# A change to a kernel

A Trainium2 kernel in raw Bass. Each change is traced through the code before it is run; then its result is given, and at the end why.

## The inputs

From the reference program:

~~~python
D_MODEL = 1024
BATCH = 1
SEQ = 1024
DEPTH = 1
DEC_BATCH = 8
DEC_SEQ = 8
PAST_LEN = 4096
PAGE_SIZE = 128
GLA_HEADS = 4
GLA_DV = D_MODEL // (2 * GLA_HEADS)
GLA_DK = GLA_DV // 2
GLA_GATE_RANK = 16
GLA_GATE_NORMALIZER = 16.0
GLA_CHUNK = 64
DIFF_HEADS = 4
DIFF_DV = D_MODEL // (2 * DIFF_HEADS)
DIFF_DH = DIFF_DV // 2
ROPE_THETA = 10000.0
Q_BLOCK = 128
_FF_RAW = -(-8 * D_MODEL // 3)
D_FF = -(-_FF_RAW // 256) * 256
PLE_DIM = 256
EPS = 1e-6
GLA_WIDTH = GLA_HEADS * GLA_DV
DIFF_WIDTH = DIFF_HEADS * DIFF_DV
MIX_WIDTH = GLA_WIDTH + DIFF_WIDTH
IN_SIZES = (GLA_HEADS * GLA_DK, GLA_HEADS * GLA_DK, GLA_WIDTH, GLA_WIDTH, GLA_GATE_RANK,
            DIFF_HEADS * 2 * DIFF_DH, DIFF_HEADS * 2 * DIFF_DH, DIFF_WIDTH)
IN_WIDTH = sum(IN_SIZES)
kernel_name = 'hybrid_gla_diffattn_step'
F32 = jnp.float32
_drawn_inputs = setup_inputs
def setup_inputs(seed: int = 0) -> dict:
    key = jax.random.key(seed)
    ks = iter(jax.random.split(key, 40))
    n_pages = PAST_LEN // PAGE_SIZE
    n_pool = (DEC_BATCH * n_pages * 5) // 4
    def nrm(shape, scale):
        return jax.random.normal(next(ks), shape, F32) * scale
    def gain(shape):
        return 1.0 + 0.05 * jax.random.normal(next(ks), shape, F32)
    perm = jax.random.permutation(next(ks), n_pool)
    page_table = perm[:DEC_BATCH * n_pages].reshape(DEC_BATCH, n_pages).astype(jnp.int32)
    return {
        'x_prompt': nrm((BATCH, SEQ, D_MODEL), 1.0),
        'x_sample': nrm((DEC_BATCH, DEC_SEQ, D_MODEL), 1.0),
        'p_prompt': nrm((DEPTH, BATCH, SEQ, PLE_DIM), 1.0),
        'p_sample': nrm((DEPTH, DEC_BATCH, DEC_SEQ, PLE_DIM), 1.0),
        'cache_k': nrm((DEPTH, n_pool, PAGE_SIZE, DIFF_HEADS, 2, DIFF_DH), 1.0),
        'cache_v': nrm((DEPTH, n_pool, PAGE_SIZE, DIFF_HEADS, DIFF_DV), 1.0),
        'state_gla': nrm((DEPTH, DEC_BATCH, GLA_HEADS, GLA_DK, GLA_DV), 1.0),
        'page_table': page_table,
        'attn_norm_g': gain((DEPTH, D_MODEL)),
        'w_in': nrm((DEPTH, D_MODEL, IN_WIDTH), D_MODEL ** -0.5),
        'w_gk2': nrm((DEPTH, GLA_GATE_RANK, GLA_HEADS * GLA_DK), GLA_GATE_RANK ** -0.5),
        'b_gk': nrm((DEPTH, GLA_HEADS * GLA_DK), 0.1),
        'q_norm_g': gain((DEPTH, DIFF_DH)),
        'k_norm_g': gain((DEPTH, DIFF_DH)),
        'lam_params': nrm((DEPTH, 4, DIFF_DH), 0.1),
        'gla_norm_g': gain((DEPTH, GLA_DV)),
        'diff_norm_g': gain((DEPTH, DIFF_DV)),
        'w_out': nrm((DEPTH, MIX_WIDTH, D_MODEL), MIX_WIDTH ** -0.5),
        'ffn_norm_g': gain((DEPTH, D_MODEL)),
        'w_ffn_gate': nrm((DEPTH, D_MODEL, D_FF), D_MODEL ** -0.5),
        'w_ffn_up': nrm((DEPTH, D_MODEL, D_FF), D_MODEL ** -0.5),
        'w_ffn_down': nrm((DEPTH, D_FF, D_MODEL), D_FF ** -0.5),
        'ple_norm_g': gain((DEPTH, D_MODEL)),
        'w_ple_gate': nrm((DEPTH, D_MODEL, D_MODEL), D_MODEL ** -0.5),
        'w_ple_proj': nrm((DEPTH, PLE_DIM, D_MODEL), PLE_DIM ** -0.5),
    }
def setup_inputs(seed=0):
    import zlib
    import numpy as np
    out = dict(_drawn_inputs(seed))
    spreads = {}
    factors = {'gla_norm_g': 3.152, 'ple_norm_g': 24.559, 'q_norm_g': 3.163, 'diff_norm_g': 3.203}
    for name, (base, spread) in spreads.items():
        noise = np.random.default_rng([zlib.crc32(name.encode()), seed]).standard_normal(out[name].shape)
        drawn = base * np.exp(spread * noise) if base else spread * noise
        out[name] = __import__('jax').numpy.asarray(drawn.astype(out[name].dtype))
    for name, factor in factors.items():
        out[name] = (out[name] * factor).astype(out[name].dtype)
    return out
~~~

## The kernel

This version passes the check below. Parts that the changes do not touch are left out, as marked.

~~~python
import math
from contextlib import ExitStack
import numpy as np
import concourse.bass as bass
from concourse import mybir
F32 = mybir.dt.float32
F32R = mybir.dt.float32r
I32 = mybir.dt.int32
ALU = mybir.AluOpType
ACT = mybir.ActivationFunctionType
AX = mybir.AxisListType
P = 128
# ... lines 13 to 15 left out
NS = DB * DS
SPAN = 364
T = 3 * SPAN
KT = D // P
# ... lines 20 to 22 left out
FF = 2816
# ... lines 24 to 29 left out
TT = NP // P + 1
# ... lines 31 to 75 left out
    m.raw, _ = m.at("w_raw", O_RAW, [P, 2, KT, P])
    m.whi, _ = m.at("w_hi", O_HL, [P, 3, KT, P], F32R)
    m.wlo, _ = m.at("w_lo", O_HL + 3 * 4096, [P, 3, KT, P], F32R)
# ... lines 79 to 101 left out
def f32(ap):
    return ap.bitcast(F32)
def spans(ap):
    return ap.rearrange("p (c n) -> p c n", n=SPAN)
def product(pe, out, whi, wlo, xhi, xlo, ks, between=()):
# ... lines 107 to 115 left out
def input_projection(nc, io, m, ps, scr, sems):
# ... lines 117 to 124 left out
    x_hi = sems("p1_x_hi")
    w_in = [sems(f"p1_w_in{u}") for u in range(2)]
    w_scaled = sems("p1_w_scaled")
    w_hi = sems("p1_w_hi")
    w_lo = sems("p1_w_lo")
    product_done = sems("p1_product_done")
    evacuated = sems("p1_evacuated")
    filled = sems("p1_filled")
    taken = sems("p1_taken")
# ... lines 134 to 149 left out
    dense, misc = ps["dense"], ps["misc"]
# ... lines 151 to 158 left out
    XT = len(fills)
# ... lines 160 to 200 left out
    with nc.Block() as block:
        @block.sync
        def _(sp):
# ... lines 204 to 210 left out
            def v_dst(t):
                new, smp = (io["new_v_prompt"], io["new_v_sample"]) if t < 4 else (scr["gv_p"], scr["gv_s"])
# ... lines 213 to 411 left out
        def _(pe):
# ... lines 413 to 452 left out
            def v_turn(t, u):
                first, second, third = turn(m.f[:, u], t * 3 + XT, (XT + 3 * u) % 2)
# ... lines 455 to 498 left out
        def _(dve):
# ... lines 500 to 509 left out
            def lo(s, slot):
                dve.wait_ge(w_hi, s + 1)
                dve.tensor_tensor(m.wlo[:, slot], m.raw[:, slot], f32(m.whi[:, slot]), ALU.subtract
                                  ).then_inc(w_lo, 1)
# ... lines 514 to 698 left out
def gla(nc, io, m, ps, scr, sems):
# ... lines 700 to 710 left out
    dense, misc = ps["dense"], ps["misc"]
# ... lines 712 to 1056 left out
NG = NPG // 4
NKV = DB * NG
LAG = NG + 1
# ... lines 1060 to 1069 left out
class Ring:
    SLOTS = 3
    def __init__(self):
# ... lines 1073 to 1079 left out
        for t in range(STEPS):
# ... lines 1081 to 1083 left out
            b, last = divmod(t - LAG - NG, NG)
# ... lines 1085 to 1091 left out
            b, last = divmod(t - NG, NG)
            if last == 0 and 0 <= b < DB:
                use(("new_s", b), "dve")
    def slot(self, key):
        return self.index[key] % self.SLOTS
    def filled(self, key):
# ... lines 1098 to 1112 left out
def attention(nc, io, m, ps, scr, sems):
# ... lines 1114 to 1134 left out
    bank = lambda n: ps["all"][:, n, :]
# ... lines 1136 to 1154 left out
    with nc.Block() as block:
# ... lines 1156 to 1289 left out
        def _(pe):
# ... lines 1291 to 1371 left out
            def turn_p(v):
                pe.wait_ge(d["exp_done"], v + 1)
                emptied(("p", v))
                for p in range(4):
                    ins = pe.transpose(ring_bank(("p", v))[:, p * P:p * P + P], m.pg[:, v % 2, p * P:p * P + P], ident)
                ins.then_inc(d["ring_filled"], 1)
# ... lines 1378 to 1432 left out
        def _(dve):
# ... lines 1434 to 1521 left out
            def take_p(v):
                dve.wait_ge(d["ring_filled"], ring.filled(("p", v)))
# ... lines 1524 to 1534 left out
            def finalize(b):
                dve.wait_ge(d["final"], b * 4 + 3)
                dve.wait_ge(d["pv_done"], NG * b + NG)
                if b:
                    dve.wait_ge(d["ring_filled"], ring.filled(("merge", b - 1)))
# ... lines 1540 to 1571 left out
KH = 4
A11, A12, A21, S3, S2, S1, A22, S4 = range(8)
UNIT_AT = (2, 5, 6, 7, 0, 1, 3, 4)
UNIT_FREE = (2, 4, 5, 7, 8, 9, 10, 11)
B11, B13, X1, B23, B21, X2, X3, X4, B22 = range(9)
PRODUCTS = ((A11, B11, 0, True), (A11, B13, 1, True), (A12, B23, 1, False), (A12, B21, 0, False),
            (A21, B13, 5, True), (A22, B23, 5, False), (S3, X3, 3, True), (S2, X2, 2, True),
            (S1, X1, 4, True), (A22, X4, 6, True), (S4, B22, 7, True))
NPROD, NUNIT, NEV = 11, 8, 9
GATE_TILES = FF // P
DOWN_GROUPS = ((0, 4), (8, 4), (16, 3))
# ... lines 1583 to 1592 stand in the diff
    names = ("w_scaled w_hi w_lo s_added product_done p1_copied evacuated h_added g_scaled u_scaled silu_done z_done z_stored "
             "x_raw x_hi x_lo ss_full rb_ln rb_done new_h_hi new_h_lo new_h_sq new_h_sum")
    s = {n: sems("p6_" + n) for n in names.split()}
    s["w_in"] = [sems(f"p6_w_in{u}") for u in range(2)]
    s["x_in"] = [sems(f"p6_x_in{n}") for n in range(7)]
    s["h_sq"], s["h_sum"] = sems("p5_h_sq"), sems("p5_h_sum")
    return s
def raw_of(m, t, unit):
    k = half_tiles(t)
    u, a = {A11: (0, 0), A12: (0, k), A21: (1, 0), A22: (1, k)}[unit]
    return m.raw[:, u, a:a + k, :]
def unit_source(m, t, unit):
    if unit in (S1, S2, S3, S4):
        return m.sraw[:, (S1, S2, S3, S4).index(unit), 0:half_tiles(t), :]
    return raw_of(m, t, unit)
def wait_raw(eng, s, t, u):
    if t < GATE_TILES:
        eng.wait_ge(s["w_scaled"], 2 * t + u + 1)
    else:
        eng.wait_ge(s["w_in"][u], 16 * (t + 1))
def unit_hi(act, m, s, t, unit):
    if t:
        act.wait_ge(s["product_done"], NPROD * (t - 1) + UNIT_FREE[unit])
    if unit in (S1, S2, S3, S4):
        act.wait_ge(s["s_added"], 4 * t + 1 + (S1, S3, S2, S4).index(unit))
    else:
        wait_raw(act, s, t, 0 if unit in (A11, A12) else 1)
    act.activation(m.uhi[unit][:, 0:half_tiles(t), :], unit_source(m, t, unit), ACT.Copy).then_inc(s["w_hi"], 1)
def unit_lo(dve, m, s, t, unit):
    dve.wait_ge(s["w_hi"], NUNIT * t + unit + 1)
    n = half_tiles(t)
    dve.tensor_tensor(m.ulo[unit][:, 0:n, :], unit_source(m, t, unit), f32(m.uhi[unit][:, 0:n, :]), ALU.subtract
                      ).then_inc(s["w_lo"], 1)
def unit_sums(dve, m, s, t):
    for u in range(2):
        wait_raw(dve, s, t, u)
    if t:
        dve.wait_ge(s["w_lo"], NUNIT * t)
# ... lines 1631 to 1637 left out
def hcols(m, k0, c, n=KH):
    return m.h[:, k0:k0 + n, c * SPAN:c * SPAN + SPAN]
def dense_memory(m):
# ... lines 1641 to 1644 left out
    both, o = m.at("rstd_and_products", O_RB, [P, 2, T])
# ... lines 1646 to 1656 left out
    m.xhi7, m.xlo7, m.xhif, m.xlof = ([parts[name, 0][:, n] for n in range(3)] + [parts[name, 1][:, n] for n in range(6)]
                                      for name in ("hi", "lo", "hi_raw", "lo_raw"))
    m.x_first = parts["hi", 0], parts["lo", 0]
    unit = KH * P * 4
# ... lines 1661 to 1671 left out
    m.hhi, o = m.at("h_hi", second, [P, KT, T], F32R)
    m.hlo, _ = m.at("h_lo", O_XL, [P, KT, T], F32R)
    m.phi, o = m.at("p_hi", O_XH, [P, 2, T], F32R)
    m.plo, o = m.at("p_lo", o, [P, 2, T], F32R)
    m.pwhi, o = m.at("w_proj_hi", o, [P, 2, KT, P], F32R)
    m.pwlo, o = m.at("w_proj_lo", o, [P, 2, KT, P], F32R)
    assert o <= O_XL, o
    o = second + KT * TB + 32
    three, o = m.at("ple_gate_and_y", o, [P, 3, T])
    m.gt, m.gp = three[:, 0], three[:, 1:3]
    m.p_in, _ = m.at("p_in", o, [P, TT, PLE])
    m.ys, o = m.at("y_stage", o, [P, 2, TT, P])
# ... lines 1684 to 1689 stand in the diff
    dve.wait_ge(s["new_h_sq"], n + 1)
    if n == 0:
        dve.tensor_copy(m.acc[:, :], last_squares(m)[0]).then_inc(s["new_h_sum"], 1)
    else:
        dve.wait_ge(s["new_h_sum"], n)
        dve.tensor_tensor(m.acc[:, :], m.acc[:, :], last_squares(m)[n], ALU.add).then_inc(s["new_h_sum"], 1)
# ... lines 1696 to 1704 stand in the diff
        act.wait_ge(s["h_sum"], n + 1 - len(squares))
    act.activation(squares[n % len(squares)], m.h[:, n], ACT.Square).then_inc(s["h_sq"], 1)
def h_sum(eng, m, s, n, squares):
    eng.wait_ge(s["h_sq"], n + 1)
    if n == 0:
        eng.tensor_copy(m.acc[:, :], squares[0]).then_inc(s["h_sum"], 1)
    else:
        eng.wait_ge(s["h_sum"], n)
        eng.tensor_tensor(m.acc[:, :], m.acc[:, :], squares[n % len(squares)], ALU.add).then_inc(s["h_sum"], 1)
def rstd_pe(pe, m, ps, s):
    for q in range(3):
        if q == 2:
            pe.wait_ge(s["rb_ln"], 1)
        pe.matmul(ps["misc"][q % 2][:, 0:SPAN], const(m, "ones"), m.acc[:, q * SPAN:q * SPAN + SPAN],
# ... lines 1719 to 1726 left out
def mixer(nc, io, m, ps, scr, sems):
# ... lines 1728 to 1730 left out
    w_in = [sems(f"p5_w_in{u}") for u in range(2)]
# ... lines 1732 to 1736 left out
    dense, misc = ps["dense"], ps["misc"]
# ... lines 1738 to 1741 left out
    last = m.a_o[0:NS, TT - 1, :]
    last_ss = m.a_ss[0:NS, TT - 1, :]
    def sync(sp):
        sp.wait_ge(os_stored, 16 * H)
        sp.dma_start(last, scr["os"]).then_inc(os_in, 16)
# ... lines 1747 to 1750 left out
        with sp.Fori(0, 3) as i:
            for u in range(2):
                sp.wait_ge(s["w_lo"], 2 * i + (u + 1))
                sp.dma_start(m.raw[:, u], w_dram[:, :, bass.ds(2 * i * P + (2 + u) * P, P)]).then_inc(w_in[u], 16)
        for u, name in enumerate(("w_ffn_gate", "w_ffn_up")):
            sp.wait_ge(s["w_lo"], 7 + u)
            sp.dma_start(m.raw[:, u], io[name].rearrange("o (k p) n -> p (o k) n", p=P)[:, :, 0:P]
                         ).then_inc(ffn_w_in[u], 16)
    def gpsimd(gp):
        def scale(u, gains, done):
            gp.tensor_tensor(m.raw[:, u], m.raw[:, u], gains.unsqueeze(2).broadcast_to([P, KT, P]), ALU.mult
                             ).then_inc(done, 1)
        with gp.Fori(1, 4) as i:
            for u in range(2):
                gp.wait_ge(w_in[u], i * 16 + 16)
# ... lines 1766 to 1769 left out
    def scalar(act):
        def hi(n, u):
            act.wait_ge(s["w_scaled"], n + 1)
            if not (isinstance(n, int) and n < 2):
                act.wait_ge(s["product_done"], n - 1)
            act.activation(m.whi[:, u], m.raw[:, u], ACT.Copy).then_inc(s["w_hi"], 1)
        def o_hi(j):
            w = tokens_of(j)
            act.wait_ge(s["o_turned"], j + 1)
            act.activation(m.xhi[:, 4:8, j * P:j * P + w], misc[j % 2].rearrange("p (h t) -> p h t", t=P)[:, :, 0:w],
                           ACT.Copy).then_inc(s["o_hi"], 1)
        def take_x(first, end):
            for n in range(first, end, 2):
                k, (c0, cn) = x_steps[n][0], CHUNKS[x_steps[n][1]]
                act.wait_ge(s["x_turned"], n + 1)
                act.activation(m.h[:, k, c0:c0 + cn], misc[0][:, 0:cn], ACT.Copy).then_inc(x_taken[0], 1)
        hi(0, 0)
        for h in range(H):
            act.activation(m.xhi[:, h], m.g[:, 4 + h], ACT.Copy).then_inc(s["g_hi"], 1)
# ... lines 1789 to 1799 left out
        hi(2, 0)
        take_x(16, 24)
        hi(3, 1)
        act.wait_ge(s["x_turned"], 24)
# ... lines 1804 to 1809 stand in the diff
                act.activation(m.x_first[0][:, 0:2, n, :], spans(m.h[:, n])[:, 0:3:2, :], ACT.Copy).then_inc(f["x_hi"], 1)
            if n == KH:
                act.wait_ge(f["x_raw"], 1)
                act.activation(m.xhi7[X1], m.xlof[X1], ACT.Copy).then_inc(f["x_hi"], 1)
            if n == KT - 2:
                for unit in (A11, A12, A21, S3):
                    unit_hi(act, m, f, 0, unit)
    def tensor(pe):
# ... lines 1818 to 1846 left out
        def dense_tile(n, u, between=()):
            pe.wait_ge(s["w_lo"], n + 1)
            if not (isinstance(n, int) and n < 2):
                pe.wait_ge(s["evacuated"], n - 1)
            product(pe, dense[u], lambda k: m.whi[:, u, k, :], lambda k: m.wlo[:, u, k, :],
                    lambda k: m.xhi[:, k, :], lambda k: m.xlo[:, k, :], range(KT), between
                    ).then_inc(s["product_done"], 1)
# ... lines 1854 to 1865 left out
    def vector(dve):
        def g_lo(h):
            dve.wait_ge(s["g_hi"], h + 1)
            dve.tensor_tensor(m.xlo[:, h], m.g[:, 4 + h], f32(m.xhi[:, h]), ALU.subtract).then_inc(s["g_lo"], 1)
        def o_lo(j):
            w = tokens_of(j)
            dve.wait_ge(s["o_hi"], j + 1)
            dve.tensor_tensor(m.xlo[:, 4:8, j * P:j * P + w],
                              misc[j % 2].rearrange("p (h t) -> p h t", t=P)[:, :, 0:w],
                              f32(m.xhi[:, 4:8, j * P:j * P + w]), ALU.subtract).then_inc(s["o_lo"], 1)
        def lo(n, u):
            dve.wait_ge(s["w_hi"], n + 1)
            dve.tensor_tensor(m.wlo[:, u], m.raw[:, u], f32(m.whi[:, u]), ALU.subtract).then_inc(s["w_lo"], 1)
# ... lines 1879 to 1884 left out
        dve.tensor_tensor(m.osqs[0:NS, :], last, last, ALU.mult).then_inc(s["o_sq"], 1)
# ... lines 1886 to 1898 left out
        def take_x(first, end):
            for n in range(first, end, 2):
                k, (c0, cn) = x_steps[n][0], CHUNKS[x_steps[n][1]]
                dve.wait_ge(s["x_turned"], n + 1)
                dve.tensor_copy(m.h[:, k, c0:c0 + cn], misc[1][:, 0:cn]).then_inc(x_taken[1], 1)
            dve.wait_ge(x_taken[0], end // 2)
            dve.wait_ge(x_taken[1], end // 2)
        def evac(n):
            dve.wait_ge(s["product_done"], n + 1)
            dve.tensor_tensor(spans(m.h[:, n]), spans(m.h[:, n]), dense[n % 2][:, :, 0:SPAN], ALU.add
                              ).then_inc(s["evacuated"], 1)
        take_x(1, 16)
        evac(0)
        lo(2, 0)
        take_x(17, 24)
        evac(1)
        lo(3, 1)
        h_sum(dve, m, s, 0, two_squares(m))
        def first_lo(n):
            dve.wait_ge(f["x_hi"], n + 1)
            dve.tensor_tensor(m.x_first[1][:, 0:2, n, :], spans(m.h[:, n])[:, 0:3:2, :],
                              f32(m.x_first[0][:, 0:2, n, :]), ALU.subtract).then_inc(f["x_lo"], 1)
        first_lo(0)
        first_lo(1)
        for n in range(2, KT):
# ... lines 1924 to 1930 stand in the diff
                dve.wait_ge(s["evacuated"], KH)
                dve.tensor_tensor(m.xlof[X1], hcols(m, 0, 1), hcols(m, 0, 0), ALU.subtract).then_inc(f["x_raw"], 1)
            if n == KH:
                dve.wait_ge(f["x_hi"], KH + 1)
                dve.tensor_tensor(m.xlo7[X1], m.xlof[X1], f32(m.xhi7[X1]), ALU.subtract).then_inc(f["x_lo"], 1)
            if n == KT - 2:
# ... lines 1937 to 1947 stand in the diff
    columns = [io[n].rearrange("o (k p) n -> p (o k) n", p=P) for n in ("w_ffn_gate", "w_ffn_up")]
    w_down = io["w_ffn_down"].rearrange("o (f p) n -> p (o f) n", p=P)
    w_ple = io["w_ple_gate"].rearrange("o (k p) n -> p (o k) n", p=P)
    z_dram = scr["z"].rearrange("f p t -> p f t")
    last = TILES - 1
# ... lines 1953 to 1955 left out
    def x_hi_count(e, slot):
        return X_HI_FIRST + 9 * e + X_HI_B[slot]
    def x_lo_count(e, slot):
        return X_HI_FIRST + 9 * e + X_LO_B[slot]
    def pair_of(t):
        i = DOWN_TILES[t - GATE_TILES][1]
        return 2 * i, 2 * i + 1
    def sync(sp):
        def load(t, u):
            sp.wait_ge(s["s_added"], 4 * t)
            sp.wait_ge(s["w_lo"], NUNIT * (t - 1) + (A12 if u == 0 else A22) + 1)
            if t < GATE_TILES:
                sp.dma_start(m.raw[:, u], columns[u][:, :, t * P:t * P + P]).then_inc(w_in[u], 16)
            elif t < TILES:
# ... lines 1970 to 1972 left out
                sp.dma_start(m.raw[:, u, 0:2 * k, :], w_down[:, f0:f0 + 2 * k, c:c + P]).then_inc(w_in[u], 16)
            else:
                sp.dma_start(m.raw[:, u], w_ple[:, :, u * P:u * P + P]).then_inc(ple_w_in[u], 16)
# ... lines 1976 to 1978 left out
        def load_x(n, dst, t, free, half, c):
            f0, k = DOWN_GROUPS[epoch(t + 1)]
            sp.wait_ge(s["product_done"], NPROD * t + free)
# ... lines 1982 to 1985 left out
        for t in range(TILES):
            new = t in before_group
# ... lines 1988 to 2005 left out
    def gpsimd(gp):
        for t in range(1, GATE_TILES):
            for u in range(2):
                gp.wait_ge(w_in[u], 16 * (t + 1))
                gp.tensor_tensor(m.raw[:, u], m.raw[:, u], gain(m, "ffn").unsqueeze(2).broadcast_to([P, KT, P]),
                                 ALU.mult).then_inc(s["w_scaled"], 1)
        for u in range(2):
            gp.wait_ge(ple_w_in[u], 16)
            gp.tensor_tensor(m.raw[:, u], m.raw[:, u], gain(m, "ple").unsqueeze(2).broadcast_to([P, KT, P]),
                             ALU.mult).then_inc(ple_w_scaled, 1)
    def scalar(act):
        def x_hi(slot, source, n=KH):
            act.activation(m.xhi7[slot][:, 0:n, :], source, ACT.Copy).then_inc(s["x_hi"], 1)
        def x_hi_sum(slot, raw):
            act.wait_ge(s["x_raw"], raw)
            x_hi(slot, m.xlof[slot])
        def z_hi(t, slot):
            e, k = epoch(t), half_tiles(t)
            n = {B11: 0, B21: 1, B13: 3, B23: 5, B22: 6}.get(slot)
            if n is not None:
                act.wait_ge(x_in[n], 16 * (e + 1))
            raw = {B13: 1, B21: 3, X3: 1, X2: 2, X1: 3, X4: 4}.get(slot)
            if raw is not None:
                act.wait_ge(s["x_raw"], X_RAW_FIRST + 4 * e + raw)
            x_hi(slot, m.xlof[slot][:, 0:k, :], k)
        def copy_p1(t):
            act.wait_ge(s["product_done"], NPROD * t + 1)
            if t:
                act.wait_ge(s["evacuated"], NEV * (t - 1) + 4)
            act.activation(m.p1, bank[0], ACT.Copy).then_inc(s["p1_copied"], 1)
# ... lines 2036 to 2038 left out
        def square(n):
            t = FIRST_OF[-1] + n // 2
            act.wait_ge(s["evacuated"], NEV * (t + 1))
            act.wait_ge(s["h_added"], 3 * (t + 1 - GATE_TILES))
# ... lines 2043 to 2055 stand in the diff
        x_hi(B22, hcols(m, 4, 1))
        rstd_act(act, m, ps, s)
        for t in range(TILES):
            new, first = t in before_group, t in FIRST_OF
            if first:
                z_hi(t, B21)
            if t:
# ... lines 2063 to 2074 stand in the diff
            if t == last:
                break
            unit_hi(act, m, s, t + 1, A11)
            unit_hi(act, m, s, t + 1, A12)
            if new:
                z_hi(t + 1, B11)
            unit_hi(act, m, s, t + 1, A21)
            unit_hi(act, m, s, t + 1, S3)
            unit_hi(act, m, s, t + 1, S2)
            if new:
                z_hi(t + 1, B13)
# ... lines 2086 to 2098 stand in the diff
            k, ev = half_tiles(t), NEV * (t - 1)
            for n, (unit, slot, b, start) in enumerate(PRODUCTS):
                if n == 0 or unit != PRODUCTS[n - 1][0]:
                    pe.wait_ge(s["w_lo"], NUNIT * t + unit + 1)
                free = {0: 2, 4: 3, 6: 5, 7: 4, 8: 7, 9: 8, 10: 9}.get(n)
                if t and free:
                    pe.wait_ge(s["evacuated"], ev + free)
                if t == 0:
                    if n == 4:
                        pe.wait_ge(mixer_done, KT)
                    pe.wait_ge(s["x_lo"], X_HI_A.get(slot, 5))
                    if n == 9:
                        pe.wait_ge(s["rb_ln"], 3)
                if t in FIRST_OF:
                    pe.wait_ge(s["x_lo"], x_lo_count(epoch(t), slot))
                if n == 3:
                    pe.wait_ge(s["p1_copied"], t + 1)
                for j in range(k):
                    for w, x in ((m.uhi, m.xhi7), (m.uhi, m.xlo7), (m.ulo, m.xhi7)):
                        ins = pe.matmul(bank[b], w[unit][:, j, :], x[slot][:, j, :],
                                        start=start and j == 0 and w is m.uhi and x is m.xhi7,
                                        stop=j == k - 1 and w is m.ulo, skip_group_check=True)
                ins.then_inc(s["product_done"], 1)
                if t == 0 and n == 7:
                    pe.wait_ge(s["h_sum"], KT)
                    rstd_pe(pe, m, ps, s)
        for t in range(TILES):
            tile(t)
    def vector(dve):
        def x_lo(slot, source, hi_count, n=KH):
            dve.wait_ge(s["x_hi"], hi_count)
            dve.tensor_tensor(m.xlo7[slot][:, 0:n, :], source, f32(m.xhi7[slot][:, 0:n, :]), ALU.subtract
                              ).then_inc(s["x_lo"], 1)
        def x_raw(slot, a, b, op, n=KH):
            dve.tensor_tensor(m.xlof[slot][:, 0:n, :], a, b, op).then_inc(s["x_raw"], 1)
        def z_raw(t, slot):
            e, n = epoch(t), half_tiles(t)
            raw = X_RAW_FIRST + 4 * e
            done = NPROD * (t - 1)
            first, second = m.xhif[B21][:, 0:n, :], m.xhif[B13][:, 0:n, :]
            b11, b21 = m.xlof[B11][:, 0:n, :], m.xlof[B21][:, 0:n, :]
            if slot == X3:
                dve.wait_ge(x_in[2], 16 * (e + 1))
                dve.wait_ge(x_in[4], 16 * (e + 1))
                dve.wait_ge(s["product_done"], done + 7)
                x_raw(X3, second, first, ALU.subtract, n)
            elif slot == X2:
                dve.wait_ge(x_in[0], 16 * (e + 1))
                dve.wait_ge(s["x_raw"], raw + 1)
                dve.wait_ge(s["product_done"], done + 8)
                x_raw(X2, m.xlof[X3][:, 0:n, :], b11, ALU.add, n)
            elif slot == X1:
                dve.wait_ge(s["product_done"], done + 9)
                x_raw(X1, first, b11, ALU.subtract, n)
            else:
                dve.wait_ge(x_in[1], 16 * (e + 1))
                dve.wait_ge(s["x_raw"], raw + 2)
                dve.wait_ge(s["product_done"], done + 10)
                x_raw(X4, m.xlof[X2][:, 0:n, :], b21, ALU.subtract, n)
        def z_lo(t, slot):
            n = half_tiles(t)
            last_use = {B11: 3, B21: 4, X3: 2, X2: 4}.get(slot)
            if last_use is not None:
                dve.wait_ge(s["x_raw"], X_RAW_FIRST + 4 * epoch(t) + last_use)
            x_lo(slot, m.xlof[slot][:, 0:n, :], x_hi_count(epoch(t), slot), n)
        def evacuate(t, product, count, out, a, b, op):
            dve.wait_ge(s["product_done"], NPROD * t + product + 1)
            if count:
                dve.wait_ge(s["evacuated"], NEV * t + count)
            dve.tensor_tensor(out, a, b, op).then_inc(s["evacuated"], 1)
# ... lines 2169 to 2182 left out
        def third_of_second(t):
            if t < GATE_TILES:
# ... lines 2185 to 2190 left out
        def common(t):
            dve.wait_ge(s["p1_copied"], t + 1)
            if t:
                dve.wait_ge(s["evacuated"], NEV * t)
# ... lines 2195 to 2200 stand in the diff
                evacuate(t, 8, 5, cols(m.u, 1), m.r7, bank[4], ALU.add)
                evacuate(t, 8, 0, m.r, m.r, bank[4], ALU.add)
            else:
                h = cols(m.h[:, pair_of(t)[1]], 1)
                evacuate(t, 8, 5, h, h, bank[4], ALU.add)
                evacuate(t, 8, 0, m.r, m.r, bank[4], ALU.add)
                dve.wait_ge(s["evacuated"], NEV * t + 6)
                dve.tensor_tensor(h, h, m.r7, ALU.add).then_inc(s["h_added"], 1)
        def bottom_left(t):
            if t < GATE_TILES:
                evacuate(t, 9, 0, cols(m.u, 0), m.r7, bank[6], ALU.subtract)
                dve.wait_ge(s["evacuated"], NEV * t + 8)
                u = m.u[:, 0:2 * SPAN]
                dve.tensor_tensor(u, u, m.rb[:, 0:2 * SPAN], ALU.mult).then_inc(s["u_scaled"], 1)
            else:
                h = cols(m.h[:, pair_of(t)[1]], 0)
                dve.wait_ge(s["h_added"], 3 * (t - GATE_TILES) + 1)
                evacuate(t, 9, 0, m.r7, m.r7, bank[6], ALU.subtract)
                dve.wait_ge(s["evacuated"], NEV * t + 8)
                dve.tensor_tensor(h, h, m.r7, ALU.add).then_inc(s["h_added"], 1)
        def top_right(t):
            if t < GATE_TILES:
                g = cols(m.gt7, 1)
                evacuate(t, 10, 7, g, m.r, bank[7], ALU.add)
                dve.wait_ge(s["evacuated"], NEV * t + 9)
                dve.tensor_tensor(g, g, cols(m.rb, 1), ALU.mult).then_inc(s["g_scaled"], 1)
            else:
                h = cols(m.h[:, pair_of(t)[0]], 1)
                evacuate(t, 10, 7, h, h, bank[7], ALU.add)
                dve.wait_ge(s["evacuated"], NEV * t + 9)
                dve.tensor_tensor(h, h, m.r, ALU.add).then_inc(s["h_added"], 1)
        def hidden(t):
            dve.wait_ge(s["silu_done"], t + 1)
# ... lines 2234 to 2241 stand in the diff
        dve.wait_ge(s["x_raw"], 2)
        x_raw(X2, m.xlof[X3], hcols(m, 0, 0), ALU.add)
        dve.wait_ge(s["x_raw"], 3)
        x_lo(X3, m.xlof[X3], X_HI_A[X3])
        x_raw(X4, m.xlof[X2], hcols(m, 4, 0), ALU.subtract)
        dve.wait_ge(s["x_raw"], 4)
        x_lo(X2, m.xlof[X2], X_HI_A[X2])
        h_sum(dve, m, s, KT - 1, two_squares(m))
        x_lo(X4, m.xlof[X4], X_HI_A[X4])
        unit_lo(dve, m, s, 0, S4)
        x_lo(B22, hcols(m, 4, 1), X_HI_A[B22])
        dve.wait_ge(s["rb_done"], 1)
        for t in range(TILES):
# ... lines 2255 to 2262 stand in the diff
                bottom_right(t - 1)
                z_lo(t, X1)
                z_lo(t, X4)
                bottom_left(t - 1)
            if t:
                top_right(t - 1)
                unit_lo(dve, m, s, t, S4)
                if t <= GATE_TILES and not first:
                    hidden(t - 1)
            if first:
                z_lo(t, B22)
# ... lines 2274 to 2283 stand in the diff
                unit_lo(dve, m, s, t + 1, S3)
                bottom_right(t)
                bottom_left(t)
                for unit in (S2, S1, A22):
                    unit_lo(dve, m, s, t + 1, unit)
                continue
            if FIRST_OF[-1] < t:
                for n in pair_of(t - 1):
                    new_sum(dve, m, s, n)
            if t < last:
                unit_sums(dve, m, s, t + 1)
# ... lines 2295 to 2306 stand in the diff
                z_lo(t + 1, B23)
                z_raw(t + 1, X4)
                continue
# ... lines 2310 to 2315 stand in the diff
            if t < last:
                unit_lo(dve, m, s, t + 1, S1)
# ... lines 2318 to 2328 stand in the diff
             "gated y_done ss_full rb_ln rb_done")
    s = {n: sems("p7_" + n) for n in names.split()}
    done = {n: sems("p6_" + n) for n in ("evacuated", "h_added", "w_lo")}
    new = {"new_" + n: sems("p6_new_" + n) for n in ("h_sq", "h_sum", "h_hi", "h_lo")}
    w_in = [sems(f"p7_w_in{u}") for u in range(2)]
    stored = [sems(f"p7_stored{u}") for u in range(2)]
    dense, misc = ps["dense"], ps["misc"]
# ... lines 2336 to 2341 stand in the diff
        sp.wait_ge(done["w_lo"], NUNIT * TILES)
        sp.wait_ge(new["new_h_sum"], 6)
        sp.dma_start(m.p_in[:, 0:TT - 1, :], io["p_prompt"].rearrange("a b (j p) d -> p (a b j) d", p=P)
                     ).then_inc(s["p_in"], 16)
        sp.dma_start(m.p_in[0:NS, TT - 1, :], io["p_sample"].rearrange("a b s d -> (a b s) d")
                     ).then_inc(s["p_in"], 16)
        for f in range(2):
            sp.wait_ge(s["w_lo"], f + 1)
            sp.dma_start(m.raw[:, f], w_proj[:, f, :].rearrange("p (n c) -> p n c", c=P)).then_inc(w_in[f], 16)
        def load(n, u):
            sp.wait_ge(s["w_lo"], n + 1)
            sp.dma_start(m.raw[:, u], w_gate[:, :, bass.ds(n * P, P)]).then_inc(w_in[u], 16)
        def store(n, u):
            sp.wait_ge(s["taken"], n * 3 + (PT + 3))
# ... lines 2356 to 2370 left out
    def gpsimd(gp):
        def scale(n, u):
            gp.wait_ge(w_in[u], n * 16 + 48)
            gp.tensor_tensor(m.raw[:, u], m.raw[:, u], gain(m, "ple").unsqueeze(2).broadcast_to([P, KT, P]),
# ... lines 2375 to 2377 left out
                scale(i, u)
    def scalar(act):
        def hi(n, u):
            act.wait_ge(s["w_scaled"], n + 1)
# ... lines 2382 to 2403 stand in the diff
            act.activation(m.gt, m.gt, ACT.Sigmoid).then_inc(s["sigmoid_done"], 1)
        with act.Fori(0, 3) as i:
            for u in range(2):
                hi(2 * i + (2 + u), u)
                sigmoid(2 * i + u)
        sigmoid(6)
        sigmoid(7)
    def tensor(pe):
# ... lines 2412 to 2422 stand in the diff
            def third(q, a, b):
                pe.wait_ge(s["taken"], n * 3 + (PT + q - 1))
                for j in range(a, b):
                    w = tokens_of(j)
                    ins = pe.transpose(misc[(u + q) % 2][0:w, (j - a) * P:(j - a) * P + P],
                                       m.gp[:, u, j * P:j * P + w], ident)
                ins.then_inc(s["filled"], 1)
            parts = [lambda q=q, a=a, b=b: third(q, a, b) for q, (a, b) in enumerate(thirds)]
            return [(3, [lambda: pe.wait_ge(s["y_done"], n + 1), parts[0]]), (5, [parts[1]]), (6, [parts[2]])]
        def tile(n, u, between=()):
            pe.wait_ge(s["w_lo"], n + 1 if n < 2 else n + 3)
# ... lines 2434 to 2440 stand in the diff
            else:
                pe.wait_ge(s["taken"], PT)
                pe.wait_ge(new["new_h_sum"], KT)
                rstd_pe(pe, m, ps, s)
                pe.wait_ge(s["pad_set"], 2)
                pe.wait_ge(s["w_lo"], 4)
            product(pe, dense[1], lambda k: proj(m.pwhi, n, k), lambda k: proj(m.pwlo, n, k),
# ... lines 2448 to 2456 stand in the diff
            for part in parts:
                part()
    def vector(dve):
# ... lines 2460 to 2483 stand in the diff
                dve.wait_ge(stored[u], 32 * uses)
            for q, (a, b) in enumerate(thirds):
                dve.wait_ge(s["filled"], n * 3 + (PT + q + 1))
                full = min(b, TT - 1)
                bank = misc[(u + q) % 2]
# ... lines 2489 to 2492 left out
                ins.then_inc(s["taken"], 1)
# ... lines 2494 to 2499 left out
        def result(n, u):
            dve.wait_ge(s["sigmoid_done"], n + 1)
            dve.wait_ge(s["proj_done"], n + 1)
            if not (isinstance(n, int) and n < 2):
                dve.wait_ge(s["filled"], n * 3 + (PT - 3))
# ... lines 2505 to 2580 left out
def step_program(nc, io):
    with ExitStack() as stack:
# ... lines 2583 to 2586 left out
        banks = stack.enter_context(nc.psum_tensor("psum", [P, 8, 512], F32))
        ps = {"all": banks, "dense": [banks[:, 3 * u:3 * u + 3, :] for u in range(2)],
              "misc": [banks[:, 6 + u, :] for u in range(2)]}
        scr = {name: nc.dram_tensor(f"scratch_{name}", shape, F32, kind="Internal").ap()
# ... lines 2591 to 2617 left out
def kernel(**inputs):
# ... lines 2619 to 2631 left out
    host.update(cache_k=a["cache_k"].reshape(POOL, PAGE, H * P), cache_v=a["cache_v"].reshape(POOL, PAGE, H * DV),
                gains=gains, consts=consts, cos=cos, sin=sin)
    nc = _bacc.Bacc("TRN2", target_bir_lowering=False, num_devices=1)
    arrays, io = {}, {}
    for name, v in host.items():
        arrays[f"in_{name}"] = np.ascontiguousarray(v)
        io[name] = nc.dram_tensor(f"in_{name}", v.shape, mybir.dt.from_np(v.dtype), kind="ExternalInput").ap()
    for name, shape, _ in _OUTS:
        io[name] = nc.dram_tensor(f"out_{name}", shape, F32, kind="ExternalOutput").ap()
# ... lines 2641 to 2643 left out
~~~

## The check

Each version is built for the chip and then run in the instruction-level simulator with its race detector on. The run must end, and the outputs must be finite and agree with the reference within bounds. A version can fail by a data race, a semaphore race, a deadlock, NaN or inf, wrong values, a read of memory that it has not written, or a refusal by the build. The simulator fills memory that was never written with NaN and refuses most reads of bytes that still belong to an earlier tile.

## Change 1, to the kernel above

~~~diff
--- before.py
+++ after.py
@@ -1583,10 +1583,10 @@
 DOWN_TILES = [(g, i) for g in range(len(DOWN_GROUPS)) for i in range(KT // 2)]
 TILES = GATE_TILES + len(DOWN_TILES)
 FIRST_OF = [GATE_TILES + g * (KT // 2) for g in range(len(DOWN_GROUPS))]
-X_HI_A = {B23: 6, B21: 7, X3: 8, X2: 9, X4: 10, B22: 11}
+X_HI_A = {B23: 7, B21: 8, X3: 9, X2: 10, X4: 11, B22: 12}
 X_HI_B = {B11: 1, B13: 2, B23: 3, B21: 4, X3: 5, X2: 6, X1: 7, X4: 8, B22: 9}
 X_LO_B = {B11: 1, B13: 2, B23: 3, B21: 4, X3: 5, X2: 6, X1: 7, X4: 8, B22: 9}
-X_HI_FIRST, X_RAW_FIRST = 11, 4
+X_HI_FIRST, X_RAW_FIRST = 12, 4
 def half_tiles(t):
     return KH if t < GATE_TILES else DOWN_GROUPS[DOWN_TILES[t - GATE_TILES][0]][1]
 def ffn_sems(sems):
@@ -1684,6 +1684,7 @@
     assert o <= END, o
 def two_squares(m):
     return m.squares
+H_ORDER = (0, 1, 4, 2, 3, 5, 6, 7)
 def last_squares(m):
     return [m.gt7, m.u] * 3 + [m.squares[0], m.gp[:, 0]]
 def new_sum(dve, m, s, n):
@@ -1696,9 +1697,11 @@
 def new_square(act, m, s, n):
     act.activation(last_squares(m)[n], m.h[:, n], ACT.Square).then_inc(s["new_h_sq"], 1)
 def new_hi(act, m, s, n):
+    n = H_ORDER[n]
     act.activation(m.hhi[:, n], m.h[:, n], ACT.Copy).then_inc(s["new_h_hi"], 1)
 def new_lo(dve, m, s, n):
     dve.wait_ge(s["new_h_hi"], n + 1)
+    n = H_ORDER[n]
     dve.tensor_tensor(m.hlo[:, n], m.h[:, n], f32(m.hhi[:, n]), ALU.subtract).then_inc(s["new_h_lo"], 1)
 def h_square(act, m, s, n, squares):
     if n >= len(squares):
@@ -1804,6 +1807,8 @@
         for n in range(KT):
             if 4 <= n + 2 < KT:
                 hi(n + 2, n % 2)
+            if n == KT - 1:
+                break
             act.wait_ge(s["evacuated"], n + 1)
             h_square(act, m, s, n, two_squares(m))
             if n < KH:
@@ -1924,7 +1929,8 @@
             evac(n)
             if n + 2 < KT:
                 lo(n + 2, n % 2)
-            h_sum(dve, m, s, n - 1, two_squares(m))
+            if n < KT - 1:
+                h_sum(dve, m, s, n - 1, two_squares(m))
             if n < KH:
                 first_lo(n)
             if n == KH - 1:
@@ -1937,11 +1943,13 @@
                 unit_sums(dve, m, f, 0)
                 for unit in (A11, A12, A21, S3):
                     unit_lo(dve, m, f, 0, unit)
+                h_sum(dve, m, s, n, two_squares(m))
     return sync, gpsimd, scalar, tensor, vector
 def ffn(nc, io, m, ps, scr, sems):
     s = ffn_sems(sems)
     w_in, x_in = s["w_in"], s["x_in"]
     mixer_done = sems("p5_evacuated")
+    mixer_products = sems("p5_product_done")
     ple_w_in = [sems(f"p7_w_in{u}") for u in range(2)]
     ple_w_scaled, ple_w_hi, ple_w_lo = sems("p7_w_scaled"), sems("p7_w_hi"), sems("p7_w_lo")
     bank = [ps["all"][:, b, 0:SPAN] for b in range(8)]
@@ -2043,13 +2051,17 @@
             if 2 <= n < 6:
                 act.wait_ge(s["new_h_sum"], n - 1)
             new_square(act, m, s, n)
+        act.wait_ge(mixer_products, KT)
+        act.wait_ge(mixer_done, KT - 1)
+        x_hi(B23, hcols(m, KH, 2, KH - 1), KH - 1)
         act.wait_ge(mixer_done, KT)
-        x_hi(B23, hcols(m, 4, 2))
+        act.activation(m.xhi7[B23][:, KH - 1:KH, :], hcols(m, KT - 1, 2, 1), ACT.Copy).then_inc(s["x_hi"], 1)
         x_hi(B21, hcols(m, 4, 0))
         x_hi_sum(X3, 2)
         copy_p1(0)
         for unit in (S2, S1, A22):
             unit_hi(act, m, s, 0, unit)
+        h_square(act, m, s, KT - 1, two_squares(m))
         x_hi_sum(X2, 3)
         x_hi_sum(X4, 4)
         unit_hi(act, m, s, 0, S4)
@@ -2063,12 +2075,10 @@
                 unit_hi(act, m, s, t, S4)
                 copy_p1(t)
             if first:
-                for slot in (X3, X2, X1, X4):
+                for slot in (X3, X2, X1, X4, B22):
                     z_hi(t, slot)
             if 1 <= t <= GATE_TILES:
                 silu(t - 1)
-            if first:
-                z_hi(t, B22)
             if FIRST_OF[-1] < t:
                 for n in pair_of(t - 1):
                     square(n)
@@ -2086,13 +2096,12 @@
                 z_hi(t + 1, B23)
             unit_hi(act, m, s, t + 1, S1)
             unit_hi(act, m, s, t + 1, A22)
-        for u in range(2):
-            act.wait_ge(ple_w_scaled, u + 1)
-            act.wait_ge(s["product_done"], NPROD * last + 8 + u)
-            act.activation(m.whi[:, u], m.raw[:, u], ACT.Copy).then_inc(ple_w_hi, 1)
-        act.wait_ge(s["product_done"], NPROD * last + 9)
-        for n in range(3):
+        for n in range(6):
+            act.wait_ge(s["product_done"], NPROD * last + (5, 5, 5, 9, 9, 9)[n])
             new_hi(act, m, s, n)
+            if n >= 3 and n < 5:
+                act.wait_ge(ple_w_scaled, n - 2)
+                act.activation(m.whi[:, n - 3], m.raw[:, n - 3], ACT.Copy).then_inc(ple_w_hi, 1)
     def tensor(pe):
         pe.wait_ge(mixer_done, KT - 1)
         def tile(t):
@@ -2195,6 +2204,7 @@
             if t > GATE_TILES:
                 dve.wait_ge(s["h_added"], 3 * (t - GATE_TILES))
             evacuate(t, 7, 0, m.r, m.p1, bank[2], ALU.add)
+        def common_7(t):
             evacuate(t, 7, 4, m.r7, m.r, bank[3], ALU.add)
         def bottom_right(t):
             if t < GATE_TILES:
@@ -2234,8 +2244,11 @@
             dve.wait_ge(s["u_scaled"], t + 1)
             dve.tensor_tensor(m.u, m.gt7, m.u, ALU.mult).then_inc(s["z_done"], 1)
         dve.wait_ge(mixer_done, KT)
+        x_lo(B23, hcols(m, KH, 2, KH - 1), X_HI_A[B23] - 1, KH - 1)
+        dve.wait_ge(s["x_hi"], X_HI_A[B23])
+        dve.tensor_tensor(m.xlo7[B23][:, KH - 1:KH, :], hcols(m, KT - 1, 2, 1), f32(m.xhi7[B23][:, KH - 1:KH, :]),
+                          ALU.subtract).then_inc(s["x_lo"], 1)
         x_raw(X3, hcols(m, 4, 1), hcols(m, 0, 1), ALU.subtract)
-        x_lo(B23, hcols(m, 4, 2), X_HI_A[B23])
         x_lo(B21, hcols(m, 4, 0), X_HI_A[B21])
         for unit in (S2, S1, A22):
             unit_lo(dve, m, s, 0, unit)
@@ -2255,8 +2268,8 @@
             new, first = t in before_group, t in FIRST_OF
             if first:
                 z_lo(t, B21)
-                common(t - 1)
-                for unit in (S2, S1, A22):
+                common_7(t - 1)
+                for unit in (S3, S2, S1, A22):
                     unit_lo(dve, m, s, t, unit)
                 z_lo(t, X3)
                 z_lo(t, X2)
@@ -2274,10 +2287,12 @@
             third(t)
             top_left(t)
             if first:
-                for unit in (A11, A12, A21):
-                    unit_lo(dve, m, s, t + 1, unit)
+                unit_lo(dve, m, s, t + 1, A11)
                 third_of_second(t)
                 common(t)
+                unit_lo(dve, m, s, t + 1, A12)
+                unit_lo(dve, m, s, t + 1, A21)
+                common_7(t)
                 if t == GATE_TILES:
                     hidden(t - 1)
                 unit_sums(dve, m, s, t + 1)
@@ -2295,12 +2310,30 @@
                 unit_lo(dve, m, s, t + 1, A11)
                 unit_lo(dve, m, s, t + 1, A12)
             third_of_second(t)
+            if t == last:
+                for n in (0, 1):
+                    dve.wait_ge(s["product_done"], NPROD * t + 6)
+                    new_lo(dve, m, s, n)
+                common(t)
+                common_7(t)
+                dve.wait_ge(s["product_done"], NPROD * t + 8)
+                new_lo(dve, m, s, 2)
+                bottom_right(t)
+                for n in (3, 4):
+                    dve.wait_ge(s["product_done"], NPROD * t + 9)
+                    new_lo(dve, m, s, n)
+                bottom_left(t)
+                dve.wait_ge(s["product_done"], NPROD * t + 10)
+                dve.wait_ge(ple_w_hi, 1)
+                dve.tensor_tensor(m.wlo[:, 0], m.raw[:, 0], f32(m.whi[:, 0]), ALU.subtract).then_inc(ple_w_lo, 1)
+                new_lo(dve, m, s, 5)
+                break
             if t < last:
                 unit_lo(dve, m, s, t + 1, A21)
             if new:
                 z_raw(t + 1, X3)
                 z_raw(t + 1, X2)
-                unit_lo(dve, m, s, t + 1, S3)
+                common(t)
                 z_raw(t + 1, X1)
                 z_lo(t + 1, B11)
                 z_lo(t + 1, B13)
@@ -2310,6 +2343,7 @@
             if t < last:
                 unit_lo(dve, m, s, t + 1, S3)
             common(t)
+            common_7(t)
             if t < last:
                 unit_lo(dve, m, s, t + 1, S2)
             bottom_right(t)
@@ -2318,11 +2352,9 @@
             bottom_left(t)
             if t < last:
                 unit_lo(dve, m, s, t + 1, A22)
-        dve.wait_ge(ple_w_hi, 1)
-        dve.wait_ge(s["product_done"], NPROD * last + 10)
-        dve.tensor_tensor(m.wlo[:, 0], m.raw[:, 0], f32(m.whi[:, 0]), ALU.subtract).then_inc(ple_w_lo, 1)
         top_right(last)
-        new_lo(dve, m, s, 0)
+        dve.wait_ge(ple_w_hi, 2)
+        dve.tensor_tensor(m.wlo[:, 1], m.raw[:, 1], f32(m.whi[:, 1]), ALU.subtract).then_inc(ple_w_lo, 1)
     return sync, gpsimd, scalar, tensor, vector
 def embedding(nc, io, m, ps, scr, sems):
     names = ("w_scaled w_hi w_lo p_in p_hi pad_set filled taken gate_done proj_done gate_scaled sigmoid_done "
@@ -2336,6 +2368,9 @@
     ident = const(m, "ident")
     thirds = [(0, 3), (3, 6), (6, 9)]
     PT = 6
+    def p_bank(n):
+        width = 4 * P if n < 4 else NS
+        return ps["all"][:, (5, 3, 4, 6, 7, 7)[n], (n == 5) * NS:(n == 5) * NS + width]
     w_gate = io["w_ple_gate"].rearrange("o (k p) n -> p (o k) n", p=P)
     w_proj = io["w_ple_proj"].rearrange("o (f p) n -> p (o f) n", p=P)
     def sync(sp):
@@ -2382,22 +2417,20 @@
             if not (isinstance(n, int) and n < 2):
                 act.wait_ge(s["gate_done"], n - 1)
             act.activation(m.whi[:, u], m.raw[:, u], ACT.Copy).then_inc(s["w_hi"], 1)
-        for n in range(3, KT):
-            if n == 6:
-                act.wait_ge(done["evacuated"], NEV * TILES)
-                act.wait_ge(done["h_added"], 3 * (TILES - GATE_TILES))
+        act.wait_ge(done["evacuated"], NEV * TILES)
+        act.wait_ge(done["h_added"], 3 * (TILES - GATE_TILES))
+        for n in (6, 7):
             new_hi(act, m, new, n)
-        for n in (6, 7):
-            new_square(act, m, new, n)
         act.preload_act_table_set("natural_log_exp_and_others")
         for n in range(PT):
             c0, cn = CHUNKS[n // 2]
-            act.wait_ge(s["filled"], n + 1)
-            act.activation(m.phi[:, n % 2, c0:c0 + cn], misc[n % 2][:, 0:cn], ACT.Copy).then_inc(s["p_hi"], 1)
-            if n == 2:
-                for f in range(2):
-                    act.wait_ge(w_in[f], 32)
-                    act.activation(m.pwhi[:, f], m.raw[:, f], ACT.Copy).then_inc(s["w_hi"], 1)
+            act.wait_ge(s["filled"], n + 1 if n < 4 else PT)
+            act.activation(m.phi[:, n % 2, c0:c0 + cn], p_bank(n), ACT.Copy).then_inc(s["p_hi"], 1)
+        for n in (6, 7):
+            new_square(act, m, new, n)
+        for f in range(2):
+            act.wait_ge(w_in[f], 32)
+            act.activation(m.pwhi[:, f], m.raw[:, f], ACT.Copy).then_inc(s["w_hi"], 1)
         rstd_act(act, m, ps, s)
         def sigmoid(n):
             act.wait_ge(s["gate_scaled"], n + 1)
@@ -2412,11 +2445,10 @@
         def turn_p(n):
             if n == 0:
                 pe.wait_ge(s["p_in"], 32)
-            if n >= 2:
-                pe.wait_ge(s["taken"], n - 1)
+            pe.wait_ge(done["evacuated"], NEV * (TILES - 1) + (3, 5, 7, 8, 9, 9)[n])
             for j in ((0, 1, 2, 3), (4, 5, 6, 7), (8,))[n // 2]:
                 w = tokens_of(j)
-                ins = pe.transpose(misc[n % 2][:, j % 4 * P:j % 4 * P + w],
+                ins = pe.transpose(p_bank(n)[:, j % 4 * P:j % 4 * P + w],
                                    m.p_in[0:w, j, n % 2 * P:n % 2 * P + P], ident[0:w, 0:w])
             ins.then_inc(s["filled"], 1)
         def turn(n, u):
@@ -2434,7 +2466,7 @@
             if n:
                 pe.wait_ge(s["gate_scaled"], n)
             product(pe, dense[0], lambda k: m.whi[:, u, k, :], lambda k: m.wlo[:, u, k, :],
-                    lambda k: m.hhi[:, k, :], lambda k: m.hlo[:, k, :], range(KT), between
+                    lambda k: m.hhi[:, k, :], lambda k: m.hlo[:, k, :], H_ORDER if n == 0 else range(KT), between
                     ).then_inc(s["gate_done"], 1)
             if n:
                 pe.wait_ge(s["gated"], n)
@@ -2448,9 +2480,10 @@
                     lambda k: m.phi[:, k, :], lambda k: m.plo[:, k, :], range(2)).then_inc(s["proj_done"], 1)
         def proj(w, n, k):
             return w[:, k, n, :]
+        for n in range(PT):
+            turn_p(n)
         pe.wait_ge(new["new_h_lo"], 1)
-        tile(0, 0, [(k, [lambda k=k: pe.wait_ge(new["new_h_lo"], k + 2)] * (k + 1 < KT)
-                     + [lambda k=k: turn_p(k - 1)] * (1 <= k <= PT)) for k in range(KT)])
+        tile(0, 0, [(k, [lambda k=k: pe.wait_ge(new["new_h_lo"], k + 2)]) for k in range(KT - 1)])
         for n in range(1, KT):
             tile(n, n % 2, turn(n - 1, 1 - n % 2))
         for _, parts in turn(7, 1):
@@ -2460,24 +2493,21 @@
         def lo(n, u):
             dve.wait_ge(s["w_hi"], n + 1 if isinstance(n, int) and n < 2 else n + 3)
             dve.tensor_tensor(m.wlo[:, u], m.raw[:, u], f32(m.whi[:, u]), ALU.subtract).then_inc(s["w_lo"], 1)
-        for n in range(1, KT):
+        for n in (6, 7):
             new_lo(dve, m, new, n)
-        lo(1, 1)
-        for n in (6, 7):
-            new_sum(dve, m, new, n)
-        dve.wait_ge(new["new_h_sum"], KT)
         dve.memset(f32(m.phi[:, :, NP + NS:T]), 0.0).then_inc(s["pad_set"], 1)
         dve.memset(f32(m.plo[:, :, NP + NS:T]), 0.0).then_inc(s["pad_set"], 1)
         for n in range(PT):
             c0, cn = CHUNKS[n // 2]
-            dve.wait_ge(s["p_hi"], n + 1)
-            dve.tensor_tensor(m.plo[:, n % 2, c0:c0 + cn], misc[n % 2][:, 0:cn], f32(m.phi[:, n % 2, c0:c0 + cn]),
+            dve.wait_ge(s["p_hi"], n + 1 if n < 4 else PT)
+            dve.tensor_tensor(m.plo[:, n % 2, c0:c0 + cn], p_bank(n), f32(m.phi[:, n % 2, c0:c0 + cn]),
                               ALU.subtract).then_inc(s["taken"], 1)
-            if n == 2:
-                for f in range(2):
-                    dve.wait_ge(s["w_hi"], f + 3)
-                    dve.tensor_tensor(m.pwlo[:, f], m.raw[:, f], f32(m.pwhi[:, f]), ALU.subtract
-                                      ).then_inc(s["w_lo"], 1)
+        for n in (6, 7):
+            new_sum(dve, m, new, n)
+        dve.wait_ge(new["new_h_sum"], KT)
+        for f in range(2):
+            dve.wait_ge(s["w_hi"], f + 3)
+            dve.tensor_tensor(m.pwlo[:, f], m.raw[:, f], f32(m.pwhi[:, f]), ALU.subtract).then_inc(s["w_lo"], 1)
         dve.wait_ge(s["rb_done"], 1)
         def stage(n, u, uses=None):
             if uses is not None:
~~~

### Trace

1. Hunks in order.
 - `X_HI_A` and `X_HI_FIRST` go up by one.
 - `H_ORDER` is added; `new_hi`/`new_lo` map their index through it (`hhi`, `hlo`).
 - Mixer scalar: the n=7 square is dropped. Mixer vector: `h_sum(6)` moves to the end of n=6.
 - ffn: new handle `mixer_products`; B23 hi and lo split into 3+1 rows; `h_square(7)` placed after A22.
 - ffn scalar: B22 hi goes ahead of `silu`; the tail has six `new_hi` plus two `whi` copies.
 - ffn vector: `common` splits into `common` and `common_7`; S3 lo moves from the `new` to the `first` trip; there is a new t==last branch; `wlo[1]` moves in.
 - embedding: `p_bank` replaces `misc` for the p transposes; squares, sums and projection splits are reordered; tile 0 uses `H_ORDER`.

2. x_hi counts. The mixer gives 4 from `x_first` and 1 from X1, so 5. B23's two parts give 6 and 7, then B21 8, X3 9, X2 10, X4 11, B22 12. These equal the new table and `X_HI_FIRST = 12`. The lo side also makes two B23 increments, so PE's `X_HI_A.get(slot, 5)` waits for both parts.

3. B23 early write. Does ACT overwrite the mixer's `xhi` too soon? It waits `mixer_products` at KT, so product 8 is finished reading. `hcols(m, KH, 2, KH - 1)` reads h rows 4..6, covered by `mixer_done` at 7. Row 7 follows `mixer_done` at 8. DVE begins after KT and waits x_hi 6, then 7. The mixer's own naming line is left out; "p5_evacuated" and "p5_w_in" follow the same scheme.

4. Squares. Mixer DVE now runs `h_sum` 0, then 1..5 at n=2..6, then 6 at the end of n=6. `h_sum(6)` needs h_sq 7, given by ACT at n=6 before its `unit_hi` calls. `h_square(7)` waits h_sum 6, so `squares[1]` has been consumed by sum 5. DVE's `h_sum(KT - 1)` follows `x_lo(X2)`, whose x_hi 10 comes after the square on ACT. `squares[1]` was already live through that sum, so the later write meets no new tenant. PE waits h_sum 8 after n=7, which needs x_lo 10 only. No cycle.

5. `new` trip, t=21. DVE does A21 lo, X3, X2, then `common(21)`. It needs product_done 231+8, which `z_raw` X2 already required (done+8), and p1_copied 22, which ACT gives in its own trip 21. It is evacuation 4 of the tile. At t=22 `common_7(21)` waits NEV*21+4 and is number 5; `bottom_right` follows as 6 and 7. The order still matches PE's `free` table: bank 3 at 5, bank 2 at 4. `copy_p1(22)` waits NEV*21+4, now met earlier.
 w_lo order is A11, A12, A21 at t=21, then S3, S2, S1, A22, S4 at t=22, in index order. PE's wait at n=5 of tile 22, for A22's lo, already counts S3's, so can something wait on S3 before DVE reaches it? DVE first waits for B21 hi (from ACT) and product 8 of tile 21; neither needs tile 22's S3.

6. `first` trip. A11, `third_of_second`, `common`, A12, A21, `common_7`. `common(22)` needs product 8 of tile 22; S2 and X2 lo were done earlier in the trip. A12 and A21 hi come from ACT after `silu(21)`, whose input is from `top_right(21)`, already done. S3's hi waits on `unit_sums(23)`, which precedes its lo. No cycle.

7. B22 hi ahead of `silu(21)`: could its load sit behind the store of z tile 21, which needs `hidden(21)`? Sync's order is left out, but DVE's `z_lo(t, B22)` already preceded `hidden(t - 1)` at t=22, so that load cannot depend on `hidden(21)`. ACT has also passed `copy_p1(22)` by then, hence product 243, which is beyond all of tile 21.

8. Last tile, hi side. `hhi` at `second` takes 8·4368 bytes per partition; three slots of 5824 bytes equal four rows. The printed sizes fit first-part hi then lo there, although those placement lines are left out. Rows 0 and 1 then cover B11/B13 hi, row 4 covers B11 lo; last use of these is n=4, so the wait is 5. Rows 2, 3, 5 reach B13 or X1, last read at n=8, so the wait is 9. That is exactly (5,5,5,9,9,9) under `H_ORDER`. Their h data: rows 4 and 5 finish in tile 32, and ACT's `square(4)`/`square(5)` waited NEV*33 and h_added 33 in the same trip.

9. Lo side. `hlo` fills `O_XL`, with slots B23, B21, X2, X3, X4, B22 by the index order. Rows 0 and 1 need B23 and B21 done: B23's last read is n=5, wait 6. Row 4 is in X3 (n=6), wait 8. Rows 2 and 3 touch B21 and X2 (n=7), wait 9. Row 5 touches X4 (n=9), wait 10. Rows 6 and 7 run in embedding behind new_h_hi 7 and 8, which ACT gives after all evacuations.
 `whi[0]` and `whi[1]` now follow product 9, no weaker than the old 8 and 9. `wlo[0]` keeps its 10; `wlo[1]` follows `top_right(last)`, product 11.

10. Tail deadlock. DVE's `new_lo(4)` needs new_h_hi 5, after ACT's `whi[0]`, after ple_w_scaled 1, after the load that waits on s_added 136 and w_lo of tile 33's A12. DVE has given these in trip 32. The load's printed waits do not include the last evacuations. PE's last products wait only for tile 32's evacuations, finished in trip 33.

11. p transposes. Banks 5, 3, 4, 6, 7, 7 wait for evacuations 3, 5, 7, 8, 9, 9 of tile 33, which match the `free` counts per bank. Do two engines meet in bank 7? The Trainium skill's PSUM page makes any two engines on one bank × quadrant collide, reads with reads included. n=4 takes columns 0:64 and n=5 takes 64:128; ACT waits filled 6 for both, DVE waits p_hi 6 for both, so PE, ACT and DVE take turns. For n<4, DVE waits p_hi n+1 on a bank of its own. Shapes: j=8 writes [128, 64], width NS. `rstd_pe` in banks 6/7 and `dense[1]` (3–5) wait `taken` 6; `dense[0]` follows the full evacuation wait.

12. Tile 0 with `H_ORDER`. It begins with 0 and ends with 7, as range(KT) does. `product`'s body is left out. If hooks are keyed by position, each wait is exact. If by k value, after k=1 the count is 3, enough for row 4; after k=4 it is 6, enough for rows 2, 3, 5; then 7 and 8. Either reading is safe.

13. Embedding order. w_hi runs 1, 2 (ple), 3, 4 (projection); w_lo the same, matching sync's f+1 and PE's 4. ACT: rows 6, 7, six phi copies, squares, pwhi, rstd. DVE: lo 6, 7, pads, six plo, sums, pwlo. PE gets taken 6 and new_h_sum 8 before `rstd_pe`. No wait points backwards. `phi` overwrites slots whose products are done. The squares moved past phi/plo write `squares[0]` and `gp[:, 0]`; neither lies under `phi` or `plo`, though the layout lines are partly left out.

14. No fault is found. The riskiest access is DVE's early `hlo` rows over live x slots; `dve.wait_ge(s["product_done"], NPROD * t + 6)` and its 8, 9, 10 siblings close it. What remains rests on left-out layout lines. Forecast: the version passes.

Verdict before the run: it passes the check (chance of passing: 86 in 100).

### Result

The version passed the check. It also gave the right result on a Trainium2 chip.

## Why change 1 passed

A near version failed with a data race:

~~~text
PsumBankConflict: PSUM bank conflict (core 0): Activation READ(psum) and the earlier PE WRITE(psum) both use PSUM bank 7, partitions 0-31, and nothing orders them: the earlier instruction is PE instruction #10392 and engine Activation is only synchronized with PE instructions through #10391.
Prior Instruction I-25403 :  PE Matmult wait:S[p6_evacuated]>=306 out=[dt.float32@psum_set+3648:[[4096, 128], [1, 64]]] in=[dt.float32@consts_49_set:[[1122, 64], [1, 64]], dt.float32@p_in_164_set+2176:[[2304, 64], [1, 128]]] start_tensor_calc=True stop_tensor_calc=True is_transpose=True tile_size=(64, 128) tile_position=(0, 0)  update:S[p7_filled]++1
[cut]
~~~

From that version to this one:

~~~diff
--- before.py
+++ after.py
@@ -2425,5 +2425,5 @@
         for n in range(PT):
             c0, cn = CHUNKS[n // 2]
-            act.wait_ge(s["filled"], n + 1)
+            act.wait_ge(s["filled"], n + 1 if n < 4 else PT)
             act.activation(m.phi[:, n % 2, c0:c0 + cn], p_bank(n), ACT.Copy).then_inc(s["p_hi"], 1)
         for n in (6, 7):
@@ -2500,5 +2500,5 @@
         for n in range(PT):
             c0, cn = CHUNKS[n // 2]
-            dve.wait_ge(s["p_hi"], n + 1)
+            dve.wait_ge(s["p_hi"], n + 1 if n < 4 else PT)
             dve.tensor_tensor(m.plo[:, n % 2, c0:c0 + cn], p_bank(n), f32(m.phi[:, n % 2, c0:c0 + cn]),
                               ALU.subtract).then_inc(s["taken"], 1)
~~~

The easiest break is PSUM bank 7 in the embedding. `p_bank` gives n=4 and n=5 one bank: columns 0 to 64 and 64 to 128. The Trainium skill's PSUM page says two engines on one bank × quadrant collide even at disjoint columns, reads against reads included.

The near version waited `n + 1` on both sides. Its message names PE #10392 with output at +3648, which is 7·512 + 64, and input at +2176, which is 8·256 + 128. That is the n=5 transpose; its wait of 306 is 9·33 + 9. Activation was synchronized only through #10391, likely the n=4 transpose, so the colliding read is likely the n=4 `phi` copy after `filled` 5.

Here `act.wait_ge(s["filled"], n + 1 if n < 4 else PT)` holds that copy until both transposes end. The DVE line `dve.wait_ge(s["p_hi"], n + 1 if n < 4 else PT)` keeps its n=4 read off Activation's n=5 read; that second pair is not in the part of the message printed here, and no run with only the first wait changed is shown. Banks 5, 3, 4 and 6 each hold a single n.

The trace in hindsight. The forecast was right. Step 11 decided it: it put n=4 and n=5 in bank 7 and quoted both waits of 6, the lines the near version lacked. Recounted: x_hi 7 to 12 for the A slots, 34 tiles with last 33, s_added 136, product 243, evacuation 306, and four rows of 4368 bytes equal to three slots of 5824.

Steps 3, 7, 8, 12 and 13 leaned on left-out lines: the mixer's semaphore name, sync's loads, the layout, `product`'s body, and where `squares` lies. The pass shows no fault at those places in this run. In step 8 row 5 needs only product 5, so its wait of 9 is more than enough.

To carry over. When small transposes are moved into freed PSUM banks, check every bank × quadrant that two of them share: each engine's access there must be ordered after the other engine's earlier ones, even where the columns are disjoint and both only read.
